# A change to a kernel

A Trainium2 kernel in Tile. Each change is traced through the code before it is run; then its result is given, and at the end why.

## The reference

~~~python
import jax, jax.numpy as jnp
from jax import lax
import numpy as np
D_MODEL = 1024
BATCH = 1
SEQ = 2048
DEPTH = 1
N_HEADS_ATTN = 8
HEAD_DIM = 64
ATTN_WIDTH = N_HEADS_ATTN * HEAD_DIM
IDX_HEADS = 8
IDX_DIM = 32
TOPK_MAX = 256
Q_BLOCK = 128
CONV_WIDTH = D_MODEL - ATTN_WIDTH
CONV_GROUPS = 8
CONV_K = 3
MIX_WIDTH = ATTN_WIDTH + CONV_WIDTH
ROPE_THETA = 500000.0
ROPE_DIM = HEAD_DIM // 4
D_FF = ((-(-8 * D_MODEL // 3)) + 255) // 256 * 256
DEEPNORM_ALPHA = (2.0 * DEPTH) ** 0.25
DEEPNORM_BETA = (8.0 * DEPTH) ** -0.25
EPS = 1e-5
NEG_INF = -1e30
IN_SPLITS = (ATTN_WIDTH, HEAD_DIM, HEAD_DIM, IDX_HEADS * IDX_DIM, IDX_DIM, IDX_HEADS,
             CONV_WIDTH, CONV_WIDTH, CONV_WIDTH)
IN_COLS = sum(IN_SPLITS)
kernel_name = "hymba_dsa_shortconv_deepnorm_adaln"
def rope_tables(seq_len):
    pos = jnp.arange(seq_len, dtype=jnp.float32)
    inv = ROPE_THETA ** (-(jnp.arange(0, ROPE_DIM, 2, dtype=jnp.float32) / ROPE_DIM))
    ang = pos[:, None] * inv[None, :]
    return jnp.cos(ang)[:, None, :], jnp.sin(ang)[:, None, :]
def partial_rope(x, cos, sin):
    cos = cos.astype(x.dtype)
    sin = sin.astype(x.dtype)
    half = ROPE_DIM // 2
    x1, x2, rest = x[..., :half], x[..., half:ROPE_DIM], x[..., ROPE_DIM:]
    return jnp.concatenate([x1 * cos - x2 * sin, x2 * cos + x1 * sin, rest], axis=-1)
def layer_norm(x, g, b):
    xf = x.astype(jnp.float32)
    mu = jnp.mean(xf, axis=-1, keepdims=True)
    var = jnp.mean(jnp.square(xf - mu), axis=-1, keepdims=True)
    y = (xf - mu) * lax.rsqrt(var + EPS) * g.astype(jnp.float32) + b.astype(jnp.float32)
    return y.astype(x.dtype)
def group_rms_norm(x, g, n_groups):
    bsz, s, w = x.shape
    xf = x.astype(jnp.float32).reshape(bsz, s, n_groups, w // n_groups)
    xf = xf * lax.rsqrt(jnp.mean(jnp.square(xf), axis=-1, keepdims=True) + EPS)
    return (xf.reshape(bsz, s, w) * g.astype(jnp.float32)).astype(x.dtype)
def modulate(x, shift, scale):
    return x * (1.0 + scale[:, None, :]) + shift[:, None, :]
def sparse_indexer_attention(q, k, v, qi, ki, wi, k_sel):
    bsz, s, h, dh = q.shape
    n_blk = s // Q_BLOCK
    attn_scale = HEAD_DIM ** -0.5
    key_pos = jnp.arange(s)
    ki32 = ki.astype(jnp.float32)
    def to_blocks(a):
        return jnp.moveaxis(a.reshape((bsz, n_blk, Q_BLOCK) + a.shape[2:]), 1, 0)
    def block_fn(args):
        q_b, qi_b, w_b, t_b = args
        rel = jax.nn.relu(jnp.einsum('bqhd,bsd->bqhs', qi_b.astype(jnp.float32), ki32))
        score = jnp.einsum('bqhs,bqh->bqs', rel, w_b.astype(jnp.float32))
        causal = key_pos[None, :] <= t_b[:, None]
        score = jnp.where(causal[None], score, NEG_INF)
        _, sel = lax.top_k(score, k_sel)
        valid = sel <= t_b[None, :, None]
        kg = jax.vmap(lambda kb, ib: kb[ib])(k, sel)
        vg = jax.vmap(lambda vb, ib: vb[ib])(v, sel)
        logits = jnp.einsum('bqhd,bqkd->bhqk', q_b, kg).astype(jnp.float32) * attn_scale
        logits = jnp.where(valid[:, None], logits, NEG_INF)
        p = jax.nn.softmax(logits, axis=-1).astype(v.dtype)
        return jnp.einsum('bhqk,bqkd->bqhd', p, vg)
    t_blocks = key_pos.reshape(n_blk, Q_BLOCK)
    out = lax.map(block_fn, (to_blocks(q), to_blocks(qi), to_blocks(wi), t_blocks))
    return jnp.moveaxis(out, 0, 1).reshape(bsz, s, h, dh)
def token_mixer(h, w_in, conv_w, attn_norm_g, conv_norm_g, w_out, cos, sin):
    bsz, s, _ = h.shape
    k_sel = min(TOPK_MAX, s // 4)
    proj = h @ w_in
    offsets = np.cumsum(IN_SPLITS)[:-1].tolist()
    q, k, v, qi, ki, wi, gate_b, gate_c, hc = jnp.split(proj, offsets, axis=-1)
    q = partial_rope(q.reshape(bsz, s, N_HEADS_ATTN, HEAD_DIM), cos, sin)
    k = partial_rope(k[:, :, None, :], cos, sin)[:, :, 0, :]
    qi = partial_rope(qi.reshape(bsz, s, IDX_HEADS, IDX_DIM), cos, sin)
    ki = partial_rope(ki[:, :, None, :], cos, sin)[:, :, 0, :]
    wi = wi * (IDX_HEADS ** -0.5 * IDX_DIM ** -0.5)
    attn = sparse_indexer_attention(q, k, v, qi, ki, wi, k_sel).reshape(bsz, s, ATTN_WIDTH)
    attn = group_rms_norm(attn, attn_norm_g, N_HEADS_ATTN)
    u = gate_c * hc
    u_pad = jnp.pad(u, ((0, 0), (CONV_K - 1, 0), (0, 0)))
    conv = sum(conv_w[j] * u_pad[:, j:j + s, :] for j in range(CONV_K))
    conv_out = group_rms_norm(gate_b * conv, conv_norm_g, CONV_GROUPS)
    mixed = jnp.concatenate([attn, conv_out], axis=-1)
    return mixed @ w_out
def swiglu(h, w_gate, w_up, w_down):
    return (jax.nn.silu(h @ w_gate) * (h @ w_up)) @ w_down
def setup_inputs(seed: int = 0) -> dict:
    key = jax.random.key(seed)
    ks = jax.random.split(key, 17)
    n = jax.random.normal
    f32 = jnp.float32
    L = DEPTH
    return {
        "x": n(ks[0], (BATCH, SEQ, D_MODEL), f32),
        "c": n(ks[1], (BATCH, D_MODEL), f32),
        "w_ada": n(ks[2], (L, D_MODEL, 6 * D_MODEL), f32) * (D_MODEL ** -0.5),
        "b_ada": n(ks[3], (L, 6 * D_MODEL), f32) * 0.02,
        "w_in": n(ks[4], (L, D_MODEL, IN_COLS), f32) * (D_MODEL ** -0.5),
        "conv_w": n(ks[5], (L, CONV_K, CONV_WIDTH), f32) * (CONV_K ** -0.5),
        "attn_norm_g": 1.0 + 0.1 * n(ks[6], (L, ATTN_WIDTH), f32),
        "conv_norm_g": 1.0 + 0.1 * n(ks[7], (L, CONV_WIDTH), f32),
        "w_out": n(ks[8], (L, MIX_WIDTH, D_MODEL), f32) * (MIX_WIDTH ** -0.5) * DEEPNORM_BETA,
        "ln1_g": 1.0 + 0.1 * n(ks[9], (L, D_MODEL), f32),
        "ln1_b": 0.02 * n(ks[10], (L, D_MODEL), f32),
        "w_gate": n(ks[11], (L, D_MODEL, D_FF), f32) * (D_MODEL ** -0.5),
        "w_up": n(ks[12], (L, D_MODEL, D_FF), f32) * (D_MODEL ** -0.5),
        "w_down": n(ks[13], (L, D_FF, D_MODEL), f32) * (D_FF ** -0.5) * DEEPNORM_BETA,
        "ln2_g": 1.0 + 0.1 * n(ks[14], (L, D_MODEL), f32),
        "ln2_b": 0.02 * n(ks[15], (L, D_MODEL), f32),
    }
def reference(x, c, w_ada, b_ada, w_in, conv_w, attn_norm_g, conv_norm_g, w_out,
              ln1_g, ln1_b, w_gate, w_up, w_down, ln2_g, ln2_b):
    s = x.shape[1]
    cos, sin = rope_tables(s)
    c_act = jax.nn.silu(c)
    for l in range(DEPTH):
        mod = c_act @ w_ada[l] + b_ada[l]
        sh1, sc1, g1, sh2, sc2, g2 = jnp.split(mod, 6, axis=-1)
        mix = token_mixer(modulate(x, sh1, sc1), w_in[l], conv_w[l], attn_norm_g[l],
                          conv_norm_g[l], w_out[l], cos, sin)
        x = layer_norm(DEEPNORM_ALPHA * x + g1[:, None, :] * mix, ln1_g[l], ln1_b[l])
        ff = swiglu(modulate(x, sh2, sc2), w_gate[l], w_up[l], w_down[l])
        x = layer_norm(DEEPNORM_ALPHA * x + g2[:, None, :] * ff, ln2_g[l], ln2_b[l])
    return x
_drawn_inputs = setup_inputs
def setup_inputs(seed=0):
    import zlib
    import numpy as np
    out = dict(_drawn_inputs(seed))
    spreads = {}
    factors = {'conv_norm_g': 2.842, 'ln1_b': 2.831, 'ln2_b': 2.878, 'attn_norm_g': 2.959}
    for name, (base, spread) in spreads.items():
        noise = np.random.default_rng([zlib.crc32(name.encode()), seed]).standard_normal(out[name].shape)
        drawn = base * np.exp(spread * noise) if base else spread * noise
        out[name] = __import__('jax').numpy.asarray(drawn.astype(out[name].dtype))
    for name, factor in factors.items():
        out[name] = (out[name] * factor).astype(out[name].dtype)
    return out
~~~

## The kernel

This version passes the check below. Parts that the changes do not touch are left out, as marked.

~~~python
import math
from contextlib import ExitStack
from statistics import NormalDist
import numpy as np
import concourse.bass as bass
import concourse.tile as tile
from concourse import mybir
from concourse._compat import with_exitstack
F32 = mybir.dt.float32
F16 = mybir.dt.float16
BF16 = mybir.dt.bfloat16
I32 = mybir.dt.int32
AF = mybir.ActivationFunctionType
ALU = mybir.AluOpType
AX = mybir.AxisListType
PSUM = bass.MemoryType.PSUM
DRAM = bass.MemoryType.DRAM
P = 128
D = 1024
S = 2048
NB = S // P
KT = D // P
NCH = 4
CH = 512
H = 8
DH = 64
IH = 8
# ... lines 28 to 30 left out
NF = DFF // P
G1N = 424
ALPHA = 2.0 ** 0.25
EPS = 1e-5
NEG = -1e30
WS = 64.0
SS2 = 2.0 ** 80
WI_SCALE = float(np.float32(IH ** -0.5 * ID ** -0.5)) * SS2
# ... lines 39 to 50 stand in the diff
XPULL = 20
QPULL = 20
# ... lines 53 to 58 stand in the diff
CLIP = 0.04
PROBE = 2
C_ID = 0
C_BLK = 128
C_MASK = 256
C_ROPE_C = 384
C_ROPE_S = C_ROPE_C + NB * 16
C_Z = C_ROPE_S + NB * 16
C_SL = C_Z + NB
C_N = C_SL + NB
C_EXP = C_N + NB
C_IOTA = C_EXP + NB
C_DELTA = C_IOTA + 8
C_END = C_DELTA + 8
# ... lines 73 to 101 left out
def rsqrt(V, pool, dst, src, eps):
    n = dst.shape[1]
    v = pool.tile([P, n], F32, tag=f"rv{n}", name="rv", bufs=2)
    y = pool.tile([P, n], F32, tag=f"ry{n}", name="ry", bufs=2)
    a = pool.tile([P, n], F32, tag=f"rw{n}", name="rw", bufs=2)
    i = pool.tile([P, n], I32, tag=f"ri{n}", name="ri", bufs=2)
    V.tensor_scalar(v, src, eps, None, op0=ALU.add)
    V.tensor_scalar(i, v.bitcast(I32), 1, None, op0=ALU.logical_shift_right)
    V.tensor_scalar(y.bitcast(I32), i, -1.0, float(0x5F3759DF), op0=ALU.mult, op1=ALU.add)
    V.tensor_scalar(v, v, -0.5, None, op0=ALU.mult)
    for k in range(3):
        V.tensor_tensor(a, y, y, op=ALU.mult)
        V.tensor_tensor(a, a, v, op=ALU.mult)
        V.scalar_tensor_tensor(dst if k == 2 else y, a, 1.5, y, op0=ALU.add, op1=ALU.mult)
@with_exitstack
def body(ctx: ExitStack, tc: tile.TileContext, A, out, dbg=None, force=False):
    nc = tc.nc
    V, S_, G, T = nc.vector, nc.scalar, nc.gpsimd, nc.tensor
    dma = nc.sync.dma_start
    dbg = dbg or {}
    def dram(name, shape, dt):
        pool = ctx.enter_context(tc.tile_pool(name="d_" + name, bufs=1, space=DRAM))
        return pool.tile(shape, dt, name=name)
    qi_d = [dram(f"qi_d{b}", [P, IH * P], F16) for b in range(NB)]
# ... lines 126 to 132 stand in the diff
    ct = cp.tile([P, C_END], F32, name="ct")
    dma(ct, A["const"])
    ident = ct[:, C_ID:C_ID + P]
    ident16 = cp.tile([P, P], F16, name="ident16")
    V.tensor_copy(ident16, ident)
    ones = cp.tile([P, P], F32, name="ones")
    G.memset(ones, 1.0)
# ... lines 140 to 143 left out
    b_ada, ln1g, ln1b = pp[:, 0:48], pp[:, 48:56], pp[:, 56:64]
    nrmg, cvw, cc = pp[:, 64:72], pp[:, 72:84], pp[:, 84:92]
    sc2e = cp.tile([P, KT], F32, name="sc2e")
    sh2e = cp.tile([P, KT], F32, name="sh2e")
    g_d = [dram(f"g_d{i}", [P, D], F32) for i in range(2)]
    attn = ctx.enter_context(ExitStack())
    kp = attn.enter_context(tc.tile_pool(name="kp", bufs=1))
    k1T = kp.tile([P, S], F16, name="k1T")
    k2T = kp.tile([72, S], F16, name="k2T")
    vst = kp.tile([P, NB, 129], F16, name="vst")
    flag = kp.tile([P, NB], F32, name="flag")
    front = ExitStack()
    hp = front.enter_context(tc.tile_pool(name="hp", bufs=1))
    psf = front.enter_context(tc.tile_pool(name="psf", bufs=1, space=PSUM))
    ca = cp.tile([P, KT], F32, name="ca")
    def bank():
        return psf.tile([P, CH], F32, tag="b", name="b", bufs=4)
# ... lines 161 to 168 left out
    def split_w(dst_hi, dst_lo, w):
        S_.activation(dst_hi, w, AF.Copy, scale=WS)
        V.scalar_tensor_tensor(dst_lo, w, WS, dst_hi, op0=ALU.mult, op1=ALU.subtract)
# ... lines 172 to 180 left out
    S_.activation(th, cc, AF.Exp, scale=-1.0)
    V.tensor_scalar(th, th, 1.0, None, op0=ALU.add)
    V.reciprocal(th, th)
    V.tensor_tensor(ca, th, cc, op=ALU.mult)
    def ada_acc(j):
        acc = rp0.tile([P, D], F32, tag="ada", name=f"ada{j}", bufs=2)
        for kt in range(KT):
# ... lines 188 to 229 left out
    def make_h(c):
        hi = hp.tile([P, KT, CH], F16, name=f"hi{c}")
        lo = hp.tile([P, KT, CH], F16, name=f"lo{c}")
        for k2 in range(0, KT, 2):
# ... lines 234 to 244 left out
            else:
                G.tensor_tensor(lo[:, k2:k2 + 2], r, hi[:, k2:k2 + 2], op=ALU.subtract)
        return hi, lo
    def project(ps, hi, lo, tsl, wh, wl, wsl):
        n = 0
        for k in range(KT):
            for a, b in ((hi, wh), (hi, wl), (lo, wh)):
                T.matmul(ps, a[:, k, tsl], b[:, k, wsl], start=n == 0, stop=n == 3 * KT - 1)
# ... lines 253 to 263 stand in the diff
        ra = pool.tile([P, 10, 16], F32, tag="ra", name="ra", bufs=2)[:, 0:nh]
        rb = pool.tile([P, 10, 16], F32, tag="rb", name="rb", bufs=2)[:, 0:nh]
        E.tensor_tensor(ra, t16, cosb, op=ALU.mult)
        E.tensor_tensor(rb, t16, sinb, op=ALU.mult)
        E.tensor_tensor(t16[:, :, 0:8], ra[:, :, 0:8], rb[:, :, 8:16], op=ALU.subtract)
        E.tensor_tensor(t16[:, :, 8:16], ra[:, :, 8:16], rb[:, :, 0:8], op=ALU.add)
    def proj1(b):
        hi, lo = hts[b // 4]
        tsl = slice((b % 4) * P, (b % 4 + 1) * P)
        bsl = slice(b * P, (b + 1) * P)
        ps = bank()
# ... lines 275 to 285 left out
        kk = t1[:, 288:352]
# ... lines 287 to 293 left out
        for _ in range(SKEW):
# ... lines 295 to 310 left out
    def put_qT(pool, qs, dst, name):
# ... lines 312 to 314 left out
        qT = pool.tile([P, IH, P], F16, tag="qT", name=name, bufs=2)
        S_.activation(qT.rearrange("p h t -> p (h t)"), tq, AF.Copy)
        dma(dst, qT)
    def projq(b, hi, lo):
        tsl = slice((b % 4) * P, (b % 4 + 1) * P)
        ps = bank()
        project(ps, hi, lo, tsl, wqh, wql, slice(0, 512))
        t2 = qp.tile([P, H, DH], F32, tag="t2", name=f"t2_{b}", bufs=2)
        S_.activation(t2, ps.rearrange("p (h d) -> p h d", d=DH), AF.Copy, scale=1.0 / WS)
        rope(getattr(nc, ROPE2), qp, t2[:, :, 0:16], 8, b)
        qs = qp.tile([P, H, 2, DH], F16, tag="qs", name=f"qq{b}", bufs=2)
        S_.activation(qs[:, :, 0], t2, AF.Copy)
        V.tensor_tensor(qs[:, :, 1], t2, qs[:, :, 0], op=ALU.subtract)
# ... lines 328 to 334 stand in the diff
        ps = psf.tile([P, 1024], F32, tag="x", name="xs", bufs=2)
# ... lines 336 to 342 stand in the diff
        out_r = None
        for h in range(nh):
            r = relu_of(b, h, k0, n, qT, "rp", RPB)
            G.tensor_scalar(r[:, 0:n], r[:, 0:n], wis[:, b, h:h + 1], 0.0, op0=ALU.mult, op1=ALU.add)
            prev = tie[:, k0:k0 + n] if h == 0 else out_r[:, 0:n]
            G.tensor_tensor(r[:, 0:n], r[:, 0:n], prev, op=ALU.add)
            out_r = r
# ... lines 350 to 359 left out
    def topk(blocks, scs):
# ... lines 361 to 367 left out
        mv = tk.tile([P, nb, 2], F32, tag="mv", name=f"mv_{b0}")
# ... lines 369 to 379 left out
        tcur, lo, hi = sm("tc", 2), sm("lo", 2), sm("hi", 2)
# ... lines 381 to 385 left out
        V.tensor_tensor(a, sd, cst(C_Z), op=ALU.mult)
        V.tensor_tensor(t, a, mu, op=ALU.add)
# ... lines 388 to 444 left out
        for i, b in enumerate(blocks):
# ... lines 446 to 451 left out
            pick = tk.tile([P, 8], F32, tag="pick", name="pick")
            V.scalar_tensor_tensor(pick, ct[:, C_IOTA:C_IOTA + 8], r[:, i:i + 1], m8[:, i], op0=ALU.is_equal,
                                   op1=ALU.mult, accum_out=thr[:, i:i + 1])
            yield
            u = tk.tile([P, S], BF16, tag="u", name="u", bufs=1)
            V.tensor_scalar(u[:, 0:n], scs[i], thr[:, i:i + 1], None, op0=ALU.is_lt, op1=ALU.add,
                            accum_out=flag[:, b:b + 1])
# ... lines 459 to 465 stand in the diff
            for b in blocks:
                for k0 in range(0, (b + 1) * P, 1024):
                    parts.append((gi, b, k0, min(1024, (b + 1) * P - k0)))
        qts, pools = {}, {}
        def ahead(i):
            if i < len(parts):
# ... lines 472 to 485 stand in the diff
            return False
# ... lines 487 to 507 stand in the diff
            nh, part = pools.pop(i)
            for _ in on_vector(b, sc, k0, n, qts[b], nh, part):
                search()
                yield
            if k0 + n == (b + 1) * P:
# ... lines 513 to 521 stand in the diff
    alive = [True]
    def pull(n):
        for _ in range(n):
            if alive[0]:
                try:
                    with tc.high_priority(offset=PRIO):
                        next(stream)
# ... lines 529 to 551 left out
    qp = p3.enter_context(tc.tile_pool(name="qp", reuse_waits="tile", bufs=1))
# ... lines 553 to 562 left out
    vp = p2.enter_context(tc.tile_pool(name="vp", reuse_waits="tile", bufs=1))
# ... lines 564 to 573 left out
    def cv(name, dt=F32, n=CH):
        return vp.tile([P, n], dt, tag=name, name=name, bufs=2)
    def conv(c, t, hi, lo, wh, wl):
        pss = []
        for j in (1, 2, 0):
# ... lines 579 to 597 left out
            if j == 0:
                V.scalar_tensor_tensor(y, ps, 1.0 / WS, y, op0=ALU.mult, op1=ALU.mult)
                S_.activation(g, y, AF.Square)
            yield
        pv = bank()
        T.matmul(pv, ct[:, C_BLK:C_BLK + P], g, start=True, stop=True)
# ... lines 604 to 614 stand in the diff
    for t in range(4):
        for c in range(NCH):
            if c == 1 and t < 3:
                wcs.append(load_wc(t + 1))
            g = conv(c, t, *hts[c], *wcs[t])
            for j in range(3):
# ... lines 621 to 624 left out
                pull(YPULL)
                next(ada, None)
            prev = g
    for _ in prev:
        pass
    for _ in ada:
# ... lines 631 to 903 stand in the diff
        return psb.tile([P, CH], F32, tag=tag, name=tag, bufs=bufs)
    def brow(name):
        t_ = fp.tile([P, D], F32, name=name)
        return t_
    g2b, l1g, l1b, l2g, l2b = [brow(n) for n in ("g2b", "l1g", "l1b", "l2g", "l2b")]
    dma(g2b, g_d[1])
    V.tensor_scalar(g2b, g2b, 1.0 / WS, None, op0=ALU.mult)
    for t_, n in ((l1g, "ln1_g"), (l1b, "ln1_b"), (l2g, "ln2_g"), (l2b, "ln2_b")):
        dma(t_, A[n].broadcast_to([P, D]))
    for t_ in (l1g, l1b):
        V.tensor_scalar(t_, t_, ALPHA, None, op0=ALU.mult)
    chunks = [6, 6, 5, 5]
    for grp in range(2):
        h2 = []
        for x in range(2):
            t_ = fp.tile([P, 8, KT, P], F16, tag=f"h2{x}", name=f"h2{grp}_{x}")
# ... lines 920 to 980 left out
                    xn = fp.tile([P, D], F32, tag="xn", name=f"xn{b}", bufs=2)
# ... lines 982 to 987 left out
                    st = fp.tile([P, 2, 6], F32, tag="st", name=f"fst{b}", bufs=2)
                    for hh in range(2):
                        V.bn_stats(st[:, hh], z[:, hh * CH:(hh + 1) * CH])
                    mv = fp.tile([P, 2], F32, tag="mv", name=f"fmv{b}", bufs=2)
                    V.bn_aggr(mv, st.rearrange("p a b -> p (a b)"))
                    rs = fp.tile([P, 1], F32, tag="rs", name=f"frs{b}", bufs=2)
# ... lines 994 to 998 left out
def general_topk(tc, A, s_d, u_d):
    nc = tc.nc
    V, G, dma = nc.vector, nc.gpsimd, nc.sync.dma_start
    with tc.tile_pool(name="gp", bufs=2) as gp:
# ... lines 1003 to 1008 left out
            cur = gp.tile([P, 1], I32, tag="cur", name=f"cur{b}")
# ... lines 1010 to 1052 left out
        w_out=a["w_out"][0], wg=tiles(a["w_gate"]), wu=tiles(a["w_up"]), wd=a["w_down"][0].reshape(NF, P, D),
# ... lines 1054 to 1061 left out
    A = {n: nc.dram_tensor("in_" + n, a.shape, mybir.dt.from_np(a.dtype), kind="ExternalInput").ap()
         for n, a in arrays.items()}
# ... lines 1064 to 1068 left out
~~~

## The check

Each version is built for the chip and then run in the instruction-level simulator with its race detector on. The run must end, and the outputs must be finite and agree with the reference within bounds. A version can fail by a data race, a semaphore race, a deadlock, NaN or inf, wrong values, a read of memory that it has not written, or a refusal by the build. The simulator fills memory that was never written with NaN and refuses most reads of bytes that still belong to an earlier tile. Tile gives a tile its slot at its first write; tiles of one tag take their slots in the order in which the code first writes them, while other ready work may be reordered; a deadlock over slots is found when the kernel is built.

## Change 1, to the kernel above

~~~diff
--- before.py
+++ after.py
@@ -39,12 +39,18 @@
 TGT = 252.0
 NITER = 9
 SKEW = 1
-GROUPS = [(2, 3, 4, 5), (6, 7, 8), (9, 10, 11), (12, 13), (14, 15)]
+GROUPS = [(2, 3, 4, 5), (6, 7, 8), (9, 10)]
+LATE = [(11, 12, 13), (14, 15)]
+BG = 1
+ORDER = [8, 0, 9, 1, 10, 2, 7, 3, 6, 4, 5, 11, 12, 13, 14, 15]
+KEEP = 3
+EARLY = 2
+MIXR = [0, 2, 3, 4]
 HNEXT = 3
-NPOOLS = [0, 2, 2, 2, 2]
+NPOOLS = [0] * 6 + [2] * 10
 ROPE1 = 'vector'
 ROPE2 = 'gpsimd'
-LOD = 2
+LOD = 0
 MAN_ATT = ()
 DVE_SHARE = 0.42
 POOL2 = 2
@@ -53,6 +59,7 @@
 RAW0 = 10
 XR = 3
 RPB = 2
+SCL = 1
 YPULL = 20
 PRIO = 0
 PRIO_T = 0
@@ -126,7 +133,7 @@
     q_d = [dram(f"q_d{b}", [P, H * P], F16) for b in range(NB)]
     u_d = [dram(f"u_d{b}", [P, (b + 1) * P], BF16) for b in range(2, NB)]
     s_d = [dram(f"s_d{b}", [P, (b + 1) * P], F32) for b in range(2, NB)]
-    m_d = [[[dram(f"m_d{c}_{t}_{x}", [P, CH], F16) for x in range(2)] for t in range(4)] for c in range(NCH)]
+    m_d = [dram(f"m_d{c}", [P, 4, 4, 2, P], F16) for c in range(NCH)]
     xn_d = [dram(f"xn_d{b}", [P, D], F32) for b in range(NB)]
     h2_d = [[dram(f"h2_d{b}_{x}", [P, KT * P], F16) for x in range(2)] for b in range(NB)]
     cp = ctx.enter_context(tc.tile_pool(name="cp", bufs=1))
@@ -253,11 +260,13 @@
                 n += 1
     hts = [make_h(0)]
     start.close()
-    tk = front.enter_context(tc.tile_pool(name="tk", bufs=1, side="right", reuse_waits="tile"))
-    tie = tk.tile([P, S], F16, name="tie")
+    tks = ExitStack()
+    tk = tks.enter_context(tc.tile_pool(name="tk", bufs=1, side="right", reuse_waits="tile"))
+    tb_ = front.enter_context(tc.tile_pool(name="tb_", bufs=1, side="right", reuse_waits="tile"))
+    tie = tb_.tile([P, S], F16, name="tie")
     dma(tie, A["ties"])
-    kiT = tk.tile([P, S], F16, name="kiT")
-    wis = tk.tile([P, NB, IH], F32, name="wis")
+    kiT = tb_.tile([P, S], F16, name="kiT")
+    wis = tb_.tile([P, NB, IH], F32, name="wis")
     def rope(E, pool, t16, nh, b):
         cosb = ct[:, C_ROPE_C + b * 16:C_ROPE_C + (b + 1) * 16].unsqueeze(1).broadcast_to([P, nh, 16])
         sinb = ct[:, C_ROPE_S + b * 16:C_ROPE_S + (b + 1) * 16].unsqueeze(1).broadcast_to([P, nh, 16])
@@ -328,7 +337,7 @@
         yield
         put_qT(qp, qs, q_d[b], f"qqT{b}")
     def get_qT(b):
-        qT = tk.tile([P, IH, P], F16, tag="qTr", name=f"qTr{b}", bufs=2)
+        qT = tb_.tile([P, IH, P], F16, tag="qTr", name=f"qTr{b}", bufs=2)
         dma(qT.rearrange("p h t -> p (h t)"), qi_d[b])
         return qT
     def relu_of(b, h, k0, n, qT, tag, bufs):
@@ -336,7 +345,7 @@
         for j in range(0, n, CH):
             w = min(CH, n - j)
             T.matmul(ps[:, j:j + w], qT[:, h], kiT[:, k0 + j:k0 + j + w], start=True, stop=True)
-        r = tk.tile([P, 1024], F32, tag=tag, name=tag, bufs=bufs)
+        r = tb_.tile([P, 1024], F32, tag=tag, name=tag, bufs=bufs)
         S_.activation(r[:, 0:n], ps[:, 0:n], AF.Relu)
         return r
     def on_pool(b, k0, n, qT, nh):
@@ -459,7 +468,8 @@
             G.tensor_scalar(u[:, 0:n], u[:, 0:n], NEG, 0.0, op0=ALU.mult, op1=ALU.add)
             dma(u_d[b - 2], u[:, 0:n])
             yield
-    groups = GROUPS
+    groups = [*GROUPS, *LATE]
+    early = len(GROUPS)
     def scores():
         parts = []
         for gi, blocks in enumerate(groups):
@@ -472,14 +482,13 @@
                 gi, b, k0, n = parts[i]
                 if b not in qts:
                     qts[b] = get_qT(b)
-                nh = NPOOLS[gi]
+                nh = NPOOLS[b]
                 pools[i] = (nh, on_pool(b, k0, n, qts[b], nh) if nh else None)
         searches = []
         def search():
             while searches:
                 try:
-                    with tc.high_priority(offset=PRIO_T):
-                        next(searches[0])
+                    next(searches[0])
                     return True
                 except StopIteration:
                     searches.pop(0)
@@ -487,21 +496,23 @@
         while ready[0] < 2:
             yield
         ahead(0)
-        tiles, cur = {}, -1
+        cur = -1
         for i, (gi, b, k0, n) in enumerate(parts):
-            if gi != cur:
+            if gi != cur and gi < early:
                 cur = gi
-                if gi >= 2:
-                    while len(searches) > 1:
-                        search()
-                        yield
-                big_t = tk.tile([P, sum(x + 1 for x in groups[gi]) * P], F32, tag=f"sc{gi % 2}", name=f"sc{gi}")
+                while len(searches) > 1:
+                    search()
+                    yield
+                big_t = tb_.tile([P, sum(x + 1 for x in groups[gi]) * P], F32, tag=f"sc{gi % 2}", name=f"sc{gi}")
                 col = 0
                 scs = []
             if k0 == 0:
-                sc = big_t[:, col:col + (b + 1) * P]
-                col += (b + 1) * P
-                scs.append(sc)
+                if gi < early:
+                    sc = big_t[:, col:col + (b + 1) * P]
+                    col += (b + 1) * P
+                    scs.append(sc)
+                else:
+                    sc = tb_.tile([P, S], F32, tag="scl", name=f"scl{b}", bufs=SCL)[:, 0:(b + 1) * P]
             while i + 1 < len(parts) and ready[0] < parts[i + 1][1]:
                 yield
             ahead(i + 1)
@@ -513,9 +524,21 @@
                 qts.pop(b)
                 V.tensor_tensor(sc[:, b * P:], sc[:, b * P:], ct[:, C_MASK:C_MASK + P], op=ALU.add)
                 dma(s_d[b - 2], sc)
-                if b == groups[gi][-1]:
+                if gi < early and b == groups[gi][-1]:
                     searches.append(topk(groups[gi], scs))
         while search():
+            yield
+    settled = set()
+    def late_topk(pool):
+        for blocks in LATE:
+            big_t = pool.tile([P, max(sum(x + 1 for x in g) for g in LATE) * P], F32, tag="scb", name=f"scb{blocks[0]}")
+            scs, col = [], 0
+            for b in blocks:
+                scs.append(big_t[:, col:col + (b + 1) * P])
+                col += (b + 1) * P
+                dma(scs[-1], s_d[b - 2])
+            yield from topk(blocks, scs)
+            settled.update(blocks)
             yield
     ready = [-1]
     stream = scores()
@@ -604,11 +627,11 @@
         S_.activation(g, pv, AF.Ln, bias=epst)
         S_.activation(g, g, AF.Exp, scale=-0.5)
         G.tensor_tensor(y, y, g, op=ALU.mult)
-        mh, ml = cv("mh", F16), cv("ml", F16)
-        S_.activation(mh, y, AF.Copy)
-        G.tensor_tensor(ml, y, mh, op=ALU.subtract)
-        dma(m_d[c][t][0], mh)
-        dma(m_d[c][t][1], ml)
+        m = vp.tile([P, 4, 2, P], F16, tag="m", name="m", bufs=2)
+        y4 = y.rearrange("p (a t) -> p a t", t=P)
+        S_.activation(m[:, :, 0], y4, AF.Copy)
+        G.tensor_tensor(m[:, :, 1], y4, m[:, :, 0], op=ALU.subtract)
+        dma(m_d[c][:, :, t], m)
     prev = None
     wcs = [load_wc(0)]
     ada = ada_rest()
@@ -631,273 +654,259 @@
         pass
     pull(100000)
     p2.close()
-    fl = tk.tile([P, 1], F32, name="fl")
-    fx = tk.tile([P, NB - 2], F32, name="fx")
-    V.tensor_tensor(fx, flag[:, 2:], ct[:, C_EXP + 2:C_EXP + NB], op=ALU.not_equal)
-    V.tensor_reduce(fl, fx, axis=AX.X, op=ALU.add)
-    pf = bank()
-    T.matmul(pf[0:1, 0:1], fl, ones[:, 0:1], start=True, stop=True)
-    fi = kp.tile([1, 1], I32, name="fi")
-    V.tensor_scalar(fi, pf[0:1, 0:1], 1.0 if force else 0.0, 1.0, op0=ALU.add, op1=ALU.min)
     front.close()
-    if dbg:
-        for name, src in (("k1T", k1T), ("k2T", k2T), ("vst", vst), ("flag", flag)):
-            if name in dbg:
-                dma(dbg[name], src)
-        for b in range(NB):
-            if "q" in dbg:
-                dma(dbg["q"][b], q_d[b])
-            if b >= 2 and "u" in dbg:
-                dma(dbg["u"][b, :, 0:(b + 1) * P], u_d[b - 2])
-                dma(dbg["s"][b, :, 0:(b + 1) * P], s_d[b - 2])
-        if "m" in dbg:
-            for c in range(NCH):
-                for t in range(4):
-                    for x in range(2):
-                        dma(dbg["m"][x, t, :, c * CH:(c + 1) * CH], m_d[c][t][x])
-        if "g" in dbg:
-            for i in range(2):
-                dma(dbg["g"][i], g_d[i])
-            dma(dbg["sh2"], sh2e)
-            dma(dbg["sc2"], sc2e)
-        if dbg.get("stop") == "front":
-            return
+    def attention(background=None, at_block=None, at_end=None):
+        at = ExitStack()
+        ap = at.enter_context(tc.tile_pool(name="ap", reuse_waits="tile", bufs=1))
+        psa = at.enter_context(tc.tile_pool(name="psa", reuse_waits="tile", bufs=1, space=PSUM))
+        def mbank():
+            return psa.tile([P, CH], F32, tag="m", name="m", bufs=2)
+        i4 = ap.tile([P, 4, P], BF16, name="i4")
+        V.tensor_copy(i4, ident.unsqueeze(1).broadcast_to([P, 4, P]))
+        u01 = ap.tile([P, P], BF16, name="u01")
+        V.tensor_copy(u01, ct[:, C_MASK:C_MASK + P])
+        zer = ap.tile([P, P], BF16, name="zer")
+        G.memset(zer, 0.0)
+        delta = ct[64:72, C_DELTA:C_DELTA + 8]
+        woh = ap.tile([P, KT, D], F16, name="woh")
+        wol = ap.tile([P, KT, D], F16, name="wol")
+        g1b = ap.tile([P, D], F32, tag="z", name="g1b", bufs=2)
+        dma(g1b, g_d[0])
+        for k in range(KT):
+            r = ap.tile([P, D], F32, tag="x", name="wr", bufs=KEEP)
+            dma(r, A["w_out"][k * P:(k + 1) * P])
+            V.scalar_tensor_tensor(r, r, nrmg[:, k:k + 1], g1b, op0=ALU.mult, op1=ALU.mult)
+            split_w(woh[:, k], wol[:, k], r)
+        sa = ap.tile([P, KT], F32, name="sa")
+        sb = ap.tile([P, KT], F32, name="sb")
+        V.tensor_tensor(sa, ln1g, sc2e, op=ALU.mult)
+        V.tensor_tensor(sb, ln1b, sc2e, op=ALU.mult)
+        V.tensor_tensor(sb, sb, sh2e, op=ALU.add)
+        def loads(b):
+            n_all = (b + 1) * P
+            qst = ap.tile([P, H, P], F16, tag="qst", name=f"qst{b}", bufs=3)
+            dma(qst.rearrange("p h t -> p (h t)"), q_d[b])
+            q2 = ap.tile([72, H, P], F16, tag="q2", name=f"q2_{b}", bufs=3)
+            dma(q2[0:64].rearrange("p h t -> p (h t)"), q_d[b][0:64])
+            u = ap.tile([P, S], BF16, tag="ua", name=f"ua{b}", bufs=3)
+            if b >= 2:
+                dma(u[:, 0:n_all], u_d[b - 2])
+            else:
+                if b:
+                    G.memset(u[:, 0:P], 0.0)
+                G.tensor_copy(u[:, b * P:n_all], u01)
+            return qst, q2, u
+        def maxima(b, qst, q2, u):
+            n_all = (b + 1) * P
+            nck = (n_all + 511) // 512
+            mp = ap.tile([P, H, 4], F32, tag="mp", name=f"mp{b}", bufs=2)
+            for h in range(H):
+                for j in range(nck):
+                    w = min(512, n_all - j * 512)
+                    ps = mbank()
+                    T.matmul(ps[:, 0:w], qst[:, h], k1T[:, j * 512:j * 512 + w], start=True, stop=True)
+                    jk = ap.tile([P, CH], BF16, tag="jk", name="jk", bufs=1)
+                    V.tensor_tensor_reduce(jk[:, 0:w], ps[:, 0:w], u[:, j * 512:j * 512 + w], scale=1.0, scalar=-3e38,
+                                           op0=ALU.add, op1=ALU.max, accum_out=mp[:, h, j:j + 1])
+                    yield
+            mx = ap.tile([P, 72], F32, tag="mx", name=f"mx{b}", bufs=2)
+            G.memset(mx[:, 0:64], 0.0)
+            if nck > 1:
+                V.tensor_reduce(mx[:, 64:72], mp[:, :, 0:nck], axis=AX.X, op=ALU.max)
+            else:
+                V.tensor_copy(mx[:, 64:72], mp[:, :, 0])
+            pm = mbank()
+            T.transpose(pm[0:72, 0:P], mx, ident)
+            for h in range(H):
+                V.tensor_scalar(q2[64:72, h], pm[64:72, 0:P], ct[64:72, C_DELTA + h:C_DELTA + h + 1], -1.0,
+                                op0=ALU.mult, op1=ALU.mult)
+            yield
+        def weigh(b, kt, qst, q2, u):
+            ksl = slice(kt * P, (kt + 1) * P)
+            pl_ = psa.tile([P, 2, CH], F32, tag="l", name="l", bufs=2)
+            for g in range(2):
+                hs = slice(g * 4, g * 4 + 4)
+                T.matmul(pl_[:, g], k1T[:, ksl], qst[:, hs], start=True, stop=False)
+                T.matmul(pl_[:, g], u[:, ksl], i4, start=False, stop=False)
+                T.matmul(pl_[:, g], k2T[:, ksl], q2[:, hs], start=False, stop=True)
+            p32 = ap.tile([P, 2, CH], F32, tag="p32", name="p32", bufs=4)
+            ph = ap.tile([P, 2, CH], F16, tag="ph", name="ph", bufs=4)
+            pr = ap.tile([P, 2, CH], F16, tag="pr", name="pr", bufs=4)
+            S_.activation(p32, pl_, AF.Exp, scale=DH ** -0.5)
+            S_.activation(ph, p32, AF.Copy)
+            G.tensor_tensor(pr, p32, ph, op=ALU.subtract)
+            return ph, pr
+        def values(b, kt, po, ph, pr):
+            for h in range(H):
+                g, hh = h // 4, h % 4
+                o = po[:, g, hh * 65:hh * 65 + 65]
+                lhs = ph[:, g, hh * P:(hh + 1) * P]
+                T.matmul(o, lhs, vst[:, kt, 64:129], start=kt == 0 and hh == 0, stop=False)
+                T.matmul(o[:, 0:64], lhs, vst[:, kt, 0:64], start=False, stop=False)
+                T.matmul(o, pr[:, g, hh * P:(hh + 1) * P], vst[:, kt, 64:129], start=False, stop=kt == b and hh == 3)
+        def finish(b, po):
+            ov = ap.tile([P, 2, 4, 65], F32, tag="ov", name=f"ov{b}", bufs=2)
+            S_.activation(ov, po[:, :, 0:260].rearrange("p g (h d) -> p g h d", d=65), AF.Copy)
+            o3 = ov.rearrange("p g h d -> p (g h) d")
+            sq = ap.tile([P, H, DH], F32, tag="asq", name=f"asq{b}", bufs=1)
+            V.tensor_tensor(sq, o3[:, :, 0:64], o3[:, :, 0:64], op=ALU.mult)
+            ms = ap.tile([P, 2, H], F32, tag="ms", name=f"ms{b}", bufs=2)
+            V.tensor_reduce(ms[:, 0], sq, axis=AX.X, op=ALU.add)
+            V.tensor_tensor(ms[:, 1], o3[:, :, 64], o3[:, :, 64], op=ALU.mult)
+            V.scalar_tensor_tensor(ms[:, 0], ms[:, 1], EPS * DH, ms[:, 0], op0=ALU.mult, op1=ALU.add)
+            V.tensor_scalar(ms[:, 1], ms[:, 0], 1.0 / DH, None, op0=ALU.mult)
+            rsqrt(V, ap, ms[:, 0], ms[:, 1], 0.0)
+            on = ap.tile([P, H, DH], F32, tag="on", name=f"on{b}", bufs=3)
+            V.tensor_tensor(on, o3[:, :, 0:64], ms[:, 0].unsqueeze(2).broadcast_to([P, H, DH]), op=ALU.mult)
+            return on
+        def mix(b, on, x, mc):
+            yield
+            pt = mbank()
+            for k in range(4):
+                T.transpose(pt[:, k * P:(k + 1) * P], on[:, 2 * k:2 * k + 2].rearrange("p h d -> p (h d)"), ident)
+            ah = ap.tile([P, 4, P], F16, tag="ah", name=f"ah{b}", bufs=2)
+            al = ap.tile([P, 4, P], F16, tag="al", name=f"al{b}", bufs=2)
+            p4 = pt.rearrange("p (k t) -> p k t", t=P)
+            S_.activation(ah, p4, AF.Copy)
+            V.tensor_tensor(al, p4, ah, op=ALU.subtract)
+            yield
+            z = ap.tile([P, D], F32, tag="z", name=f"z{b}", bufs=2)
+            st = ap.tile([P, 2, 6], F32, tag="st", name=f"st{b}", bufs=2)
+            for hh in range(2):
+                ns = slice(hh * CH, (hh + 1) * CH)
+                ps = mbank()
+                n = 0
+                for k in (4, 5, 6, 7, 0, 1, 2, 3):
+                    hi = ah[:, k] if k < 4 else mc[:, k - 4, 0]
+                    lo = al[:, k] if k < 4 else mc[:, k - 4, 1]
+                    for a, w in ((hi, woh), (hi, wol), (lo, woh)):
+                        T.matmul(ps, a, w[:, k, ns], start=n == 0, stop=n == 3 * KT - 1)
+                        n += 1
+                    if k % 2:
+                        yield
+                V.scalar_tensor_tensor(z[:, ns], x[:, ns], ALPHA * WS, ps, op0=ALU.mult, op1=ALU.add)
+                V.bn_stats(st[:, hh], z[:, ns])
+            mv = ap.tile([P, 2], F32, tag="mv", name=f"mvl{b}", bufs=2)
+            V.bn_aggr(mv, st.rearrange("p a b -> p (a b)"))
+            rs = ap.tile([P, 1], F32, tag="rs", name=f"rs{b}", bufs=2)
+            rsqrt(V, ap, rs, mv[:, 1:2], EPS * WS * WS)
+            V.tensor_scalar(z, z, mv[:, 0:1], rs, op0=ALU.subtract, op1=ALU.mult)
+            dma(xn_d[b], z)
+            yield
+            yield
+            h2 = ap.tile([P, KT, P], F32, tag="h2", name=f"h2_{b}", bufs=1)
+            for hh in range(2):
+                ps = mbank()
+                for k in range(4):
+                    T.transpose(ps[:, k * P:(k + 1) * P], z[:, (hh * 4 + k) * P:(hh * 4 + k + 1) * P], ident)
+                for k in range(4):
+                    kk = hh * 4 + k
+                    S_.activation(h2[:, kk], ps[:, k * P:(k + 1) * P], AF.Identity, scale=sa[:, kk:kk + 1],
+                                  bias=sb[:, kk:kk + 1])
+                yield
+            hh_ = ap.tile([P, KT, P], F16, tag="h2h", name=f"h2h{b}", bufs=2)
+            hl_ = ap.tile([P, KT, P], F16, tag="h2l", name=f"h2l{b}", bufs=2)
+            V.tensor_copy(hh_, h2)
+            G.tensor_tensor(hl_, h2, hh_, op=ALU.subtract)
+            dma(h2_d[b][0], hh_.rearrange("p k t -> p (k t)"))
+            dma(h2_d[b][1], hl_.rearrange("p k t -> p (k t)"))
+            yield
+        MIXN = 15
+        def advance(job, n):
+            while n > 0 and job[0] is not None:
+                try:
+                    next(job[0])
+                    n -= 1
+                    job[1] -= 1
+                except StopIteration:
+                    job[0] = None
+        LAG = 2
+        steps = [(p, b, kt) for p, b in enumerate(ORDER) for kt in range(b + 1)]
+        held, peaks, tiles_, outs_, mixes = {}, {}, {}, {}, []
+        def peak(p):
+            if p < NB:
+                b = ORDER[p]
+                while background is not None and any(b in g for g in LATE) and b not in settled:
+                    next(background)
+                held[p] = loads(b)
+                peaks[p] = [maxima(b, *held[p]), H * ((b + 4) // 4) + 1]
+        peak(0)
+        peak(1)
+        advance(peaks[0], 999)
+        for i in range(len(steps) + LAG):
+            if i < len(steps):
+                p, b, kt = steps[i]
+                left = b - kt
+                if kt == 0:
+                    while mixes and mixes[0][2] <= p - KEEP:
+                        advance(mixes.pop(0), 999)
+                    peak(p + 2)
+                    advance(peaks.pop(p), 999)
+                    if at_block is not None:
+                        at_block(p)
+                    mc = ap.tile([P, 4, 2, P], F16, tag="mc", name=f"mc{b}", bufs=KEEP)
+                    dma(mc, m_d[b // 4][:, b % 4])
+                    x = ap.tile([P, D], F32, tag="x", name=f"x{b}", bufs=KEEP)
+                    dma(x, A["x"][b * P:(b + 1) * P])
+                    outs_[p] = x, mc
+                tiles_[i] = weigh(b, kt, *held[p])
+            if i >= LAG:
+                pp_, pb, pk = steps[i - LAG]
+                if pk == 0:
+                    po = psa.tile([P, 2, CH], F32, tag="o", name=f"o{pb}", bufs=1)
+                values(pb, pk, po, *tiles_.pop(i - LAG))
+                if pk == pb:
+                    held.pop(pp_)
+                    mixes.append([mix(pb, finish(pb, po), *outs_.pop(pp_)), MIXN, pp_])
+            if i < len(steps):
+                if background is not None:
+                    for _ in range(BG):
+                        next(background, None)
+                near, far = peaks.get(p + 1), peaks.get(p + 2)
+                if near is not None:
+                    n = -(-near[1] // max(left - EARLY, 1))
+                    if far is not None:
+                        n = max(n, -(-(near[1] + far[1]) // max(left + ORDER[p + 1] - EARLY, 1)))
+                    k = min(n, near[1]) if near[0] is not None else 0
+                    advance(near, k)
+                    if far is not None and n > k:
+                        advance(far, n - k)
+                for _ in range(MIXR[min(len(mixes), 3)]):
+                    if mixes:
+                        advance(mixes[0], 1)
+                        if mixes[0][0] is None:
+                            mixes.pop(0)
+        for m in mixes:
+            advance(m, 999)
+        if at_end is not None:
+            at_end(mbank())
+        at.close()
+    late = [None]
+    fe = [None]
+    def early_ffn():
+        return None
+    def at_block(p):
+        if p == NB - 3:
+            for _ in late[0]:
+                pass
+            tks.close()
+            fe[0] = early_ffn()
+    fi = cp.tile([1, 1], I32, name="fi")
+    def unsettled(pf):
+        fl = cp.tile([P, 1], F32, name="fl")
+        fx = cp.tile([P, NB - 2], F32, name="fx")
+        V.tensor_tensor(fx, flag[:, 2:], ct[:, C_EXP + 2:C_EXP + NB], op=ALU.not_equal)
+        V.tensor_reduce(fl, fx, axis=AX.X, op=ALU.add)
+        T.matmul(pf[0:1, 0:1], fl, ones[:, 0:1], start=True, stop=True)
+        V.tensor_scalar(fi, pf[0:1, 0:1], 1.0 if force else 0.0, 1.0, op0=ALU.add, op1=ALU.min)
+    tc_ = tks.enter_context(tc.tile_pool(name="tc_", bufs=1, side="right", reuse_waits="tile"))
+    late[0] = late_topk(tc_)
+    attention(late[0], at_block, unsettled)
     rv = nc.values_load(fi[0:1, 0:1], min_val=0, max_val=1)
     with tc.If(rv > 0):
         general_topk(tc, A, s_d, u_d)
-    if dbg.get("stop") == "if":
-        for b in range(2, NB):
-            dma(dbg["u"][b, :, 0:(b + 1) * P], u_d[b - 2])
-        return
-    at = ExitStack()
-    ap = at.enter_context(tc.tile_pool(name="ap", reuse_waits="tile", bufs=1))
-    psa = at.enter_context(tc.tile_pool(name="psa", reuse_waits="tile", bufs=1, space=PSUM))
-    def mbank():
-        return psa.tile([P, CH], F32, tag="m", name="m", bufs=2)
-    i4 = ap.tile([P, 4, P], BF16, name="i4")
-    V.tensor_copy(i4, ident.unsqueeze(1).broadcast_to([P, 4, P]))
-    u01 = ap.tile([P, P], BF16, name="u01")
-    V.tensor_copy(u01, ct[:, C_MASK:C_MASK + P])
-    zer = ap.tile([P, P], BF16, name="zer")
-    G.memset(zer, 0.0)
-    delta = ct[64:72, C_DELTA:C_DELTA + 8]
-    woh = ap.tile([P, KT, D], F16, name="woh")
-    wol = ap.tile([P, KT, D], F16, name="wol")
-    g1b = ap.tile([P, D], F32, name="g1b")
-    dma(g1b, g_d[0])
-    for k in range(KT):
-        r = ap.tile([P, D], F32, tag="wr", name="wr", bufs=2)
-        dma(r, A["w_out"][k * P:(k + 1) * P])
-        V.scalar_tensor_tensor(r, r, nrmg[:, k:k + 1], g1b, op0=ALU.mult, op1=ALU.mult)
-        split_w(woh[:, k], wol[:, k], r)
-    sa = cp.tile([P, KT], F32, name="sa")
-    sb = cp.tile([P, KT], F32, name="sb")
-    V.tensor_tensor(sa, ln1g, sc2e, op=ALU.mult)
-    V.tensor_tensor(sb, ln1b, sc2e, op=ALU.mult)
-    V.tensor_tensor(sb, sb, sh2e, op=ALU.add)
-    mcs = {}
-    def conv_part(c):
-        m = []
-        for x in range(2):
-            t_ = ap.tile([P, 4, CH], F16, tag=f"mc{x}", name=f"mc{c}_{x}", bufs=2)
-            for t in range(4):
-                dma(t_[:, t], m_d[c][t][x])
-            m.append(t_)
-        return m
-    def loads(b):
-        n_all = (b + 1) * P
-        qst = ap.tile([P, H, P], F16, tag="qst", name=f"qst{b}", bufs=2)
-        dma(qst.rearrange("p h t -> p (h t)"), q_d[b])
-        q2 = ap.tile([72, H, P], F16, tag="q2", name=f"q2_{b}", bufs=2)
-        dma(q2[0:64].rearrange("p h t -> p (h t)"), q_d[b][0:64])
-        u = ap.tile([P, S], BF16, tag="ua", name=f"ua{b}", bufs=2)
-        if b >= 2:
-            dma(u[:, 0:n_all], u_d[b - 2])
-        else:
-            if b:
-                G.memset(u[:, 0:P], 0.0)
-            G.tensor_copy(u[:, b * P:n_all], u01)
-        return qst, q2, u
-    def maxima(b, qst, q2, u):
-        n_all = (b + 1) * P
-        nck = (n_all + 511) // 512
-        mp = ap.tile([P, H, 4], F32, tag="mp", name=f"mp{b}", bufs=2)
-        for h in range(H):
-            for j in range(nck):
-                w = min(512, n_all - j * 512)
-                ps = mbank()
-                T.matmul(ps[:, 0:w], qst[:, h], k1T[:, j * 512:j * 512 + w], start=True, stop=True)
-                jk = ap.tile([P, CH], BF16, tag="jk", name="jk", bufs=1)
-                V.tensor_tensor_reduce(jk[:, 0:w], ps[:, 0:w], u[:, j * 512:j * 512 + w], scale=1.0, scalar=-3e38,
-                                       op0=ALU.add, op1=ALU.max, accum_out=mp[:, h, j:j + 1])
-                yield
-        mx = ap.tile([P, 72], F32, tag="mx", name=f"mx{b}", bufs=2)
-        G.memset(mx[:, 0:64], 0.0)
-        if nck > 1:
-            V.tensor_reduce(mx[:, 64:72], mp[:, :, 0:nck], axis=AX.X, op=ALU.max)
-        else:
-            V.tensor_copy(mx[:, 64:72], mp[:, :, 0])
-        pm = mbank()
-        T.transpose(pm[0:72, 0:P], mx, ident)
-        for h in range(H):
-            V.tensor_scalar(q2[64:72, h], pm[64:72, 0:P], ct[64:72, C_DELTA + h:C_DELTA + h + 1], -1.0,
-                            op0=ALU.mult, op1=ALU.mult)
-        yield
-    def weigh(b, kt, qst, q2, u):
-        ksl = slice(kt * P, (kt + 1) * P)
-        pl_ = psa.tile([P, 2, CH], F32, tag="l", name="l", bufs=2)
-        for g in range(2):
-            hs = slice(g * 4, g * 4 + 4)
-            T.matmul(pl_[:, g], k1T[:, ksl], qst[:, hs], start=True, stop=False)
-            T.matmul(pl_[:, g], u[:, ksl], i4, start=False, stop=False)
-            T.matmul(pl_[:, g], k2T[:, ksl], q2[:, hs], start=False, stop=True)
-        p32 = ap.tile([P, 2, CH], F32, tag="p32", name="p32", bufs=4)
-        ph = ap.tile([P, 2, CH], F16, tag="ph", name="ph", bufs=4)
-        pr = ap.tile([P, 2, CH], F16, tag="pr", name="pr", bufs=4)
-        S_.activation(p32, pl_, AF.Exp, scale=DH ** -0.5)
-        S_.activation(ph, p32, AF.Copy)
-        G.tensor_tensor(pr, p32, ph, op=ALU.subtract)
-        return ph, pr
-    def values(b, kt, po, ph, pr):
-        for h in range(H):
-            g, hh = h // 4, h % 4
-            o = po[:, g, hh * 65:hh * 65 + 65]
-            lhs = ph[:, g, hh * P:(hh + 1) * P]
-            T.matmul(o, lhs, vst[:, kt, 64:129], start=kt == 0 and hh == 0, stop=False)
-            T.matmul(o[:, 0:64], lhs, vst[:, kt, 0:64], start=False, stop=False)
-            T.matmul(o, pr[:, g, hh * P:(hh + 1) * P], vst[:, kt, 64:129], start=False, stop=kt == b and hh == 3)
-    def finish(b, po):
-        ov = ap.tile([P, 2, 4, 65], F32, tag="ov", name=f"ov{b}", bufs=2)
-        S_.activation(ov, po[:, :, 0:260].rearrange("p g (h d) -> p g h d", d=65), AF.Copy)
-        o3 = ov.rearrange("p g h d -> p (g h) d")
-        sq = ap.tile([P, H, DH], F32, tag="asq", name=f"asq{b}", bufs=1)
-        V.tensor_tensor(sq, o3[:, :, 0:64], o3[:, :, 0:64], op=ALU.mult)
-        ms = ap.tile([P, 2, H], F32, tag="ms", name=f"ms{b}", bufs=2)
-        V.tensor_reduce(ms[:, 0], sq, axis=AX.X, op=ALU.add)
-        V.tensor_tensor(ms[:, 1], o3[:, :, 64], o3[:, :, 64], op=ALU.mult)
-        V.scalar_tensor_tensor(ms[:, 0], ms[:, 1], EPS * DH, ms[:, 0], op0=ALU.mult, op1=ALU.add)
-        V.tensor_scalar(ms[:, 1], ms[:, 0], 1.0 / DH, None, op0=ALU.mult)
-        rsqrt(V, ap, ms[:, 0], ms[:, 1], 0.0)
-        on = ap.tile([P, H, DH], F32, tag="on", name=f"on{b}", bufs=2)
-        V.tensor_tensor(on, o3[:, :, 0:64], ms[:, 0].unsqueeze(2).broadcast_to([P, H, DH]), op=ALU.mult)
-        return on
-    def mix(b, on, x):
-        yield
-        pt = mbank()
-        for k in range(4):
-            T.transpose(pt[:, k * P:(k + 1) * P], on[:, 2 * k:2 * k + 2].rearrange("p h d -> p (h d)"), ident)
-        ah = ap.tile([P, 4, P], F16, tag="ah", name=f"ah{b}", bufs=2)
-        al = ap.tile([P, 4, P], F16, tag="al", name=f"al{b}", bufs=2)
-        p4 = pt.rearrange("p (k t) -> p k t", t=P)
-        S_.activation(ah, p4, AF.Copy)
-        V.tensor_tensor(al, p4, ah, op=ALU.subtract)
-        yield
-        mh, ml = mcs[b // 4]
-        tsl = slice((b % 4) * P, (b % 4 + 1) * P)
-        z = ap.tile([P, D], F32, tag="z", name=f"z{b}", bufs=2)
-        st = ap.tile([P, 2, 6], F32, tag="st", name=f"st{b}", bufs=2)
-        for hh in range(2):
-            ns = slice(hh * CH, (hh + 1) * CH)
-            ps = mbank()
-            n = 0
-            for k in (4, 5, 6, 7, 0, 1, 2, 3):
-                hi = ah[:, k] if k < 4 else mh[:, k - 4, tsl]
-                lo = al[:, k] if k < 4 else ml[:, k - 4, tsl]
-                for a, w in ((hi, woh), (hi, wol), (lo, woh)):
-                    T.matmul(ps, a, w[:, k, ns], start=n == 0, stop=n == 3 * KT - 1)
-                    n += 1
-                if k % 2:
-                    yield
-            V.scalar_tensor_tensor(z[:, ns], x[:, ns], ALPHA * WS, ps, op0=ALU.mult, op1=ALU.add)
-            V.bn_stats(st[:, hh], z[:, ns])
-        mv = ap.tile([P, 2], F32, tag="mv", name=f"mvl{b}", bufs=2)
-        V.bn_aggr(mv, st.rearrange("p a b -> p (a b)"))
-        rs = ap.tile([P, 1], F32, tag="rs", name=f"rs{b}", bufs=2)
-        rsqrt(V, ap, rs, mv[:, 1:2], EPS * WS * WS)
-        V.tensor_scalar(z, z, mv[:, 0:1], rs, op0=ALU.subtract, op1=ALU.mult)
-        dma(xn_d[b], z)
-        yield
-        yield
-        h2 = ap.tile([P, KT, P], F32, tag="h2", name=f"h2_{b}", bufs=1)
-        for hh in range(2):
-            ps = mbank()
-            for k in range(4):
-                T.transpose(ps[:, k * P:(k + 1) * P], z[:, (hh * 4 + k) * P:(hh * 4 + k + 1) * P], ident)
-            for k in range(4):
-                kk = hh * 4 + k
-                S_.activation(h2[:, kk], ps[:, k * P:(k + 1) * P], AF.Identity, scale=sa[:, kk:kk + 1],
-                              bias=sb[:, kk:kk + 1])
-            yield
-        hh_ = ap.tile([P, KT, P], F16, tag="h2h", name=f"h2h{b}", bufs=2)
-        hl_ = ap.tile([P, KT, P], F16, tag="h2l", name=f"h2l{b}", bufs=2)
-        V.tensor_copy(hh_, h2)
-        G.tensor_tensor(hl_, h2, hh_, op=ALU.subtract)
-        dma(h2_d[b][0], hh_.rearrange("p k t -> p (k t)"))
-        dma(h2_d[b][1], hl_.rearrange("p k t -> p (k t)"))
-        yield
-    MIXN = 15
-    def advance(job, n):
-        while n > 0 and job[0] is not None:
-            try:
-                next(job[0])
-                n -= 1
-                job[1] -= 1
-            except StopIteration:
-                job[0] = None
-    LAG = 2
-    steps = [(b, kt) for b in range(NB) for kt in range(b + 1)]
-    if MAN_ATT:
-        at.enter_context(tc.manual_schedule(engines={getattr(mybir.EngineType, n) for n in MAN_ATT}))
-    held = {0: loads(0)}
-    tiles_ = {}
-    outs_ = {}
-    mixes = []
-    for _ in maxima(0, *held[0]):
-        pass
-    nxt = None
-    for i in range(len(steps) + LAG):
-        if i < len(steps):
-            b, kt = steps[i]
-            if kt == 0:
-                if b + 1 < NB:
-                    held[b + 1] = loads(b + 1)
-                    nxt = [maxima(b + 1, *held[b + 1]), H * ((b + 2 + 3) // 4) + 1]
-                else:
-                    nxt = None
-                if b % 4 == 0:
-                    mcs[b // 4] = conv_part(b // 4)
-                x = ap.tile([P, D], F32, tag="x", name=f"x{b}", bufs=2)
-                dma(x, A["x"][b * P:(b + 1) * P])
-                outs_[b] = x
-            tiles_[i] = weigh(b, kt, *held[b])
-        if i >= LAG:
-            pb, pk = steps[i - LAG]
-            if pk == 0:
-                po = psa.tile([P, 2, CH], F32, tag="o", name=f"o{pb}", bufs=1)
-            values(pb, pk, po, *tiles_.pop(i - LAG))
-            if pk == pb:
-                mixes.append([mix(pb, finish(pb, po), outs_.pop(pb)), MIXN])
-        if i < len(steps):
-            left = b - kt
-            if nxt is not None:
-                advance(nxt, -(-nxt[1] // max(left, 1)) if left else 999)
-            if mixes:
-                todo = sum(m[1] for m in mixes)
-                n = -(-todo // max(left, 1)) if len(mixes) > 1 or left < 4 else -(-todo // (left + 1))
-                m = mixes[0]
-                advance(m, min(n, 6))
-                if m[0] is None:
-                    mixes.pop(0)
-    for m in mixes:
-        advance(m, 999)
-    at.close()
+        attention()
     attn.close()
-    if dbg.get("stop") == "attn":
-        for b in range(NB):
-            dma(dbg["xn"][b], xn_d[b])
-            for x in range(2):
-                dma(dbg["h2"][b, x], h2_d[b][x])
-        return
     fp = ctx.enter_context(tc.tile_pool(name="fp", reuse_waits="tile", bufs=1))
     psb = ctx.enter_context(tc.tile_pool(name="psb", reuse_waits="tile", bufs=1, space=PSUM))
     def fbank(tag="f", bufs=8):
~~~

### Trace

**1. The diff, hunk by hunk.**
- Constants: three early groups, two `LATE` groups, a block `ORDER`, and `NPOOLS` with one entry per block.
- `m_d`: one DRAM tile per chunk, [P,4,4,2,P].
- `tk` moves to its own stack `tks`; `tie`, `kiT`, `wis`, `qTr`, the relu tiles and the score tiles go to `tb_`.
- `scores()`: late blocks use tag `scl`. `late_topk` is new and reloads `s_d` into `scb…`.
- `conv`: one tile `m` replaces `mh` and `ml`.
- Attention becomes a function; `tks` closes at position 13. The fallback flag is formed at its end, and a second call sits inside the `If`.

**2. Does `m_d` change layout between writer and reader?** The writer is `dma(m_d[c][:, :, t], m)`: destination [P,4,2,128], and `m` has the same shape, with axis 1 the block within the chunk. The reader is `m_d[b // 4][:, b % 4]`, which is [P,4(t),2,128] into `mc`. For b=9 that is chunk 2, sub-block 1. `mc[:, k - 4, 0]` is [P,128] of hi values, and index 1 is lo. Four values of t over four chunks write every byte, so the layouts agree.

**3. Do the score groups still work?**
- gi=0 and gi=1 take `sc0` and `sc1`. At gi=2, `while len(searches) > 1` finishes the first search before `sc0` is rewritten.
- Block 11 has gi=3, not below `early`, so `sc` is the `scl` tile. Its parts are k0=0 (n=1024) and k0=1024 (n=512). `sc` survives between them because only `k0 == 0` rebinds it.
- After the mask add, `dma(s_d[b - 2], sc)` writes 1536 columns, and block 12 then takes the slot.
- `NPOOLS[b]` has 16 entries, enough for b=15.
- `pull(100000)` stands before `front.close()`, so `tb_` has no later user in the printed lines.

**4. Are late masks written before they are loaded?** `peak(p)` runs `next(background)` until b is in `settled`, before `loads(b)`. ORDER[11]=11 is reached by `peak(p + 2)` at p=9, and ORDER[14]=14 at p=12. `settled.update(blocks)` precedes a yield, so the forced `next` cannot meet StopIteration first. At p=13 `peak(15)` finds 15 settled; `at_block` then exhausts the generator and closes `tc_` and `tk`, in stack order. The `u_d` write precedes its read in the code.

**5. Slots in attention: can a tile wait on work coded later?**
- `qst`, `q2` and `ua` have three slots for p, p+1 and p+2. `peak(p + 2)` reuses the slot of p-1, all of whose `weigh` calls are already coded.
- `x` and `mc` have three. At kt=0 of p, mixes with position at most p-3 are driven to the end. Tightest case: p=1 is block 0 with one step. Mix 0 is appended at the first step of p=2 and exists by p=3, where it is needed. Mix 1 is appended one step later and is finished at p=4.
- `on` has three, and mix p-3 is over before `finish(p)`.
- A mix holds one `m` bank across yields. Only `mixes[0]` is partly advanced, and a maximum releases its own bank before yielding, so the other bank serves.
- `near[1]` counts H·nck+1 yields, with (b+4)//4 equal to nck. The far generator starts only after the near one's last write of `mx` and `q2`.
- `g1b` shares `z`; its last reader is in the weight loop, before any z. No cycle appears.

**6. PSUM and the new operands.** In attention `m` is 2 banks, `l` 4 and `o` 2: eight. The flag matmul uses a passed `mbank()`, with `fl` [128,1] against `ones[:, 0:1]`, and VectorE reads it out. All flag columns 2 to 15 are written by early or late `topk`. Operands are legal.

**7. SBUF while late search and attention are both open.** The old attention had no search pool beside it; now `cp`, `kp`, `ap`, `tk` and `tc_` coexist until p=13. Bytes per partition of `ap`:
- `i4`, `u01`, `zer`: 1536; `woh`, `wol`: 32768
- `z` 8192; `x` 12288; `qst`, `q2` and `ua`: 24576
- `p32` 16384; `ph`, `pr`: 16384
- `jk` 1024; `mp`, `mx`: 832; `ov` 4160; `asq` 2048; `on` 6144
- `ah`, `al`: 4096; `h2` 4096; `h2h`, `h2l`: 8192; `mc` 6144
- `sa`, `sb`, `ms`, `st`, `mv`, `rs` and rsqrt scratch, small tiles taken as 32-byte multiples: about 960

That is about 149824. `kp`: 4096+4096+4128+64 = 12384. `cp`: `ct` is 976 columns or 3904, plus 256, 512, 368 and small ones, about 5260.

**8. Is the late score buffer counted once or twice?** Its tag is `f"scb{blocks[0]}"`, giving `scb11` and `scb14`. Different tags do not share a slot, and both are sized by the maximum, 39·128·4 = 19968. `tc_` is therefore 39936, not 19968. Running total: 149824+12384+5260+39936 = 207404. `tk` adds `u`, 4096, giving 211500. The Trainium skill's SBUF page puts usable space at about 208 KiB, or 212992. About 1.5 KB remains.

**9. What else lives in `tk`?** Visible small tags (`mv`, `tc`, `lo`, `hi`, `pick`, `thr`, `r`, `m8`) take several hundred bytes. Most of `topk` is left out, including what the counting passes write and what feeds `m8`. One further score-wide scratch (4096 bytes in BF16, 8192 in F32) exceeds the limit. Printed bytes alone do not quite reach it, so the overflow is likely rather than proved.

**10. The front's own space.** `sc0` falls from 16896 to 10752, `sc1` from 13824 to 12288, and `scl` adds 8192: net +512. `m` equals `mh` plus `ml` at 4096. The growth is small, and that total cannot be formed.

**11. The `If` body.** `attention()` opens pools after the first call's are closed, with background None, and rewrites `xn_d` and `h2_d` from the new `u_d`. No use of a closed pool is printed.

**12. Weighing.** Data flow, slot order and PSUM close. The pressing fault is space: two separate 19968-byte late buffers beside a 149824-byte attention pool leave about 1.5 KB for the rest of the search pool. The forecast is a build refusal for lack of SBUF. If the hidden search scratch is tiny, the riskiest access is the `u_d` load of a late block, closed by the `settled` loop.

Verdict before the run: the build refuses it (chance of passing: 40 in 100).

### Result

The version passed the check.

## Why change 1 passed

A near version produced NaN or inf:

~~~text
NonfiniteError: u_d14_189 has 245760 nan elements, 100%
~~~

From that version to this one:

~~~diff
--- before.py
+++ after.py
@@ -529,4 +529,5 @@
         while search():
             yield
+    settled = set()
     def late_topk(pool):
         for blocks in LATE:
@@ -538,4 +539,6 @@
                 dma(scs[-1], s_d[b - 2])
             yield from topk(blocks, scs)
+            settled.update(blocks)
+            yield
     ready = [-1]
     stream = scores()
@@ -824,4 +827,6 @@
             if p < NB:
                 b = ORDER[p]
+                while background is not None and any(b in g for g in LATE) and b not in settled:
+                    next(background)
                 held[p] = loads(b)
                 peaks[p] = [maxima(b, *held[p]), H * ((b + 4) // 4) + 1]
~~~

The place most easily broken is the load of a late block's mask. `loads(b)` issues `dma(u[:, 0:n_all], u_d[b - 2])`, while `dma(u_d[b - 2], u[:, 0:n])` is issued by `topk`, run lazily as `background`. Tile orders the two as the code issues them: a load issued before the write reads a DRAM tile nobody has written.

The guard is `while background is not None and any(b in g for g in LATE) and b not in settled:` with `next(background)`. It holds because `settled.update(blocks)` comes only after `yield from topk(blocks, scs)` is exhausted, and the following `yield` keeps the forced `next` from meeting StopIteration.

The near version lacked these lines, and its message names `u_d14`, 245760 elements = 128 × 1920, wholly NaN: exactly block 14's mask. There, until `at_block` at p=13, only `for _ in range(BG): next(background, None)` drove the search. Block 14 is position 14 of `ORDER`, so `peak(p + 2)` loads it at the start of p=12, after 78 steps and so 78 background advances. These did not bring the search to that write. The rule comes from the code's order and the NaN fill.

The second `attention()` has no background, but runs after `at_block` exhausted it.

On a chip. No chip run of this version is shown, and a pass in the simulator leaves that open.

The trace in hindsight. Step 8 went wrong. It says the tag is `f"scb{blocks[0]}"`, but the line reads `tag="scb", name=f"scb{blocks[0]}"`: only the name varies. Both late groups share one slot of a pool with `bufs=1`, so the late buffer is 39·128·4 = 19968 bytes once, not 39936.

With the trace's other sums, 149824+12384+5260+19968 = 187436, and `u` makes 191532. Against about 212,800 that leaves about 21,300 bytes, not about 1.5 KB. Step 9's claim that one more score-wide scratch exceeds the limit then falls, since 4096 or 8192 bytes fit, and with it the finding of step 12. Rereading the `pool.tile` call would have shown this.

Step 4 had found the deciding guard and closed it correctly; step 12 ranked the misread space total above it.

To carry over. When a producer becomes a generator advanced a fixed amount per step, check that something forces it past each write before the consumer's load is issued. When adding up pool space, read `tag=` where the `pool.tile` call gives one, not `name=`, to decide which tiles share a slot.
